# A change to a kernel

A Trainium2 kernel in Tile. Each change is traced through the code before it is run; then its result is given, and at the end why.

## The inputs

From the reference program:

~~~python
D_MODEL = 1024
BATCH = 1
SEQ = 512
DEPTH = 2
GRID_W = 64
CTX_LEN = 256
RET_HEADS = 4
RET_QK_DIM = 64
RET_V_DIM = 128
RET_CHUNK = 128
ATT_HEADS = 4
ATT_KV_HEADS = 2
ATT_HEAD_DIM = 128
ATT_BLOCK = 128
ROPE_THETA = 10000.0
POOL_WINDOWS = (2, 4, 8, 16)
POOL_GROUP_DIM = 128
N_BRANCH = 3
BRANCH_WIDTH = 512
FFN_DIM = 3584
N_EXPERTS = 8
TOP_K = 2
NORM_EPS = 1e-6
GN_EPS = 1e-5
RET_QK_WIDTH = RET_HEADS * RET_QK_DIM
RET_WIDTH = RET_HEADS * RET_V_DIM
ATT_Q_WIDTH = ATT_HEADS * ATT_HEAD_DIM
ATT_KV_WIDTH = ATT_KV_HEADS * ATT_HEAD_DIM
POOL_WIDTH = len(POOL_WINDOWS) * POOL_GROUP_DIM
IN_SPLITS = (RET_QK_WIDTH, RET_QK_WIDTH, RET_WIDTH, RET_WIDTH, ATT_Q_WIDTH, ATT_KV_WIDTH, ATT_KV_WIDTH, POOL_WIDTH, N_BRANCH * D_MODEL)
IN_WIDTH = sum(IN_SPLITS)
kernel_name = 'hybrid_retention_gqa_pool_moe_dit'
~~~

The reference program's inputs, by name, type and shape:

~~~text
x: float32 [1, 512, 1024]
c: float32 [1, 1024]
ctx: float32 [1, 256, 1024]
c_ctx: float32 [1024]
w_ada: float32 [2, 1024, 6144]
b_ada: float32 [2, 6144]
norm_mix: float32 [2, 1024]
norm_ffn: float32 [2, 1024]
w_in: float32 [2, 1024, 6144]
ret_decay: float32 [2, 2, 4]
ret_gn: float32 [2, 512]
attn_qn: float32 [2, 128]
attn_kn: float32 [2, 128]
pool_w: float32 [2, 4, 128, 128]
pool_scale: float32 [2, 512]
w_branch: float32 [2, 3, 512, 1024]
w_out: float32 [2, 1024, 1024]
ffn_w1: float32 [1, 1024, 3584]
ffn_w3: float32 [1, 1024, 3584]
ffn_w2: float32 [1, 3584, 1024]
moe_router: float32 [1, 1024, 8]
moe_router_b: float32 [1, 8]
moe_w1: float32 [1, 8, 1024, 3584]
moe_w3: float32 [1, 8, 1024, 3584]
moe_w2: float32 [1, 8, 3584, 1024]
final_norm: float32 [1024]
~~~

## The kernel

This version passes the check below. Parts that the changes do not touch are left out, as marked.

~~~python
import math
from contextlib import ExitStack
import numpy as np
import concourse.bass as bass
import concourse.tile as tile
from concourse import mybir
from concourse.bass import ds
from concourse._compat import with_exitstack
F32 = mybir.dt.float32
F32R = mybir.dt.float32r
BF = mybir.dt.bfloat16
I32 = mybir.dt.int32
U32 = mybir.dt.uint32
AF = mybir.ActivationFunctionType
OP = mybir.AluOpType
AX = mybir.AxisListType
PSUM = bass.MemoryType.PSUM
DRAM = bass.MemoryType.DRAM
D = 1024
L = 512
C = 256
T0 = L + C
KT = D // 128
F = 3584
FT = F // 128
NE = 8
EPS = 1e-6
# ... lines 28 to 33 left out
        self.nc, self.raws, self.raw_bufs = tc.nc, raws, raw_bufs
        self.items, self.halves, self.tiles = [], [], {}
        self.n_dma = self.n_split = self.n_used = 0
        self.pool, self.ahead, self.limit = None, 0, 0
        self.on_pool = ()
# ... lines 39 to 45 left out
    def stage(self, pool, ahead, limit):
        self.pool, self.ahead, self.limit = pool, ahead, limit
# ... lines 48 to 51 left out
    def pump(self, need=0):
        nc = self.nc
        top = min(max(self.n_used + self.ahead, self.n_used + need), self.limit, len(self.halves))
        while True:
            done = self.halves[self.n_split][0] if self.n_split < len(self.halves) else len(self.items)
            while self.n_dma < min(done + self.raw_bufs, len(self.items)):
                src = self.items[self.n_dma]
                t = self.raws[self.n_dma % len(self.raws)].tile([128, 2048], F32, name="raw")
                a = src.shape[1]
                nc.sync.dma_start(t.rearrange("p (a b) -> p a b", a=a), src)
                self.tiles[self.n_dma] = t
                self.n_dma += 1
            if self.n_split >= top:
                return
            i, v, use = self.halves[self.n_split]
            if use is not None:
                self.tiles["s", self.n_split] = use(self.tiles[i])
                self.n_split += 1
                continue
            r = v(self.tiles[i])
            a = r.shape[1]
            hi = self.pool.tile([128, 1024], F32R, name="wh")
            lo = self.pool.tile([128, 1024], F32R, name="wl")
            hv, lv = (z.rearrange("p (a b) -> p a b", a=a) for z in (hi, lo))
            nc.scalar.activation(hv, r, AF.Copy)
            (nc.gpsimd if self.n_split in self.on_pool else nc.vector).tensor_sub(lv, r, hv)
            self.tiles["s", self.n_split] = (hv, lv)
            self.n_split += 1
# ... lines 80 to 95 left out
):
    nc = tc.nc
    V, A, PE, G, SY = nc.vector, nc.scalar, nc.tensor, nc.gpsimd, nc.sync
    consts = ctx.enter_context(tc.tile_pool(name="consts", bufs=1, reuse_waits="tile"))
    rawp = ctx.enter_context(tc.tile_pool(name="rawp", bufs=2, reuse_waits="tile"))
    small = ctx.enter_context(tc.tile_pool(name="small", bufs=2, reuse_waits="tile"))
    vp = ctx.enter_context(tc.tile_pool(name="vecs", bufs=1, reuse_waits="tile"))
    dram = ctx.enter_context(tc.tile_pool(name="dram", bufs=1, space=DRAM, reuse_waits="tile"))
    def dump(name, ap):
        if dbg is not None and name in dbg:
            SY.dma_start(dbg[name], ap)
    ws = Stream(tc, [rawp], 2)
# ... lines 108 to 113 left out
    def ada_sum(li, j, nv):
        acc = {}
        def use(h):
            def fn(raw):
                if h == 0:
                    acc["t"] = st["adap"].tile([128, 2, 512], F32, name="acc")
# ... lines 120 to 140 left out
    for nm, c0, n in (("rq", 0, 2), ("rk", 2, 2), ("rv", 4, 4), ("rg", 8, 4), ("aq", 12, 4),
                      ("ak", 16, 2), ("av", 18, 2), ("u", 20, 4), ("g", 24, 24)):
# ... lines 143 to 145 left out
    ident = consts.tile([128, 128], F32, name="ident")
    lc0 = ExitStack()
    lcp = lc0.enter_context(tc.tile_pool(name="lcp", bufs=1, reuse_waits="tile"))
# ... lines 149 to 152 left out
    V.tensor_scalar(idp1, ident, 1.0, None, op0=OP.add)
    ones1 = consts.tile([128, 1], F32, name="ones1")
# ... lines 155 to 158 left out
    def rsqrt(out_ap, v, n, make=None):
# ... lines 160 to 162 left out
        V.tensor_scalar(s, v.bitcast(I32), 1, None, op0=OP.logical_shift_right)
        s2 = s if make else tl("t", I32)
# ... lines 165 to 170 left out
        for it in range(3):
# ... lines 172 to 178 left out
    def split(hi, lo, src):
        A.activation(hi, src, AF.Copy)
        V.tensor_sub(lo, src, hi)
# ... lines 182 to 192 left out
    st = {}
    later = []
# ... lines 195 to 197 left out
    def nothing():
# ... lines 199 to 203 left out
    AB = vp.tile([128, 2, 2, KT], F32, name="AB")
# ... lines 205 to 208 left out
    def modulation(li, which, norm_row, k0=0, k1=KT):
        for s in range(1 if which and li else 2):
            sh = mod[li][:, s, 24 * which + k0:24 * which + k1]
# ... lines 212 to 214 left out
    def ada_direct(j, raws, mid=None):
# ... lines 216 to 230 left out
    def ada_sum_unit(li, j, nv):
        def fn(hs):
            acc = hs[1]
# ... lines 234 to 245 left out
    class Mixer:
# ... lines 247 to 251 left out
        def proj(self, name, both):
            li = self.li
            def fn(hs):
                (wh, wl), = hs
                chunks = [(0, L), (L, T0)] if both or li == 0 else [(0, L)]
                for c0, c1 in chunks:
                    p = st["mm"].tile([128, 512], F32, name="mm")
                    pv = p[:, :c1 - c0]
# ... lines 260 to 330 left out
            p = st["s2"].tile([128, 2, 512], F32, name="s2")
# ... lines 332 to 343 left out
            p = st["s2"].tile([128, 2, 512], F32, name="s2")
# ... lines 345 to 352 left out
            p = st["s2"].tile([128, 2, 512], F32, name="s2")
# ... lines 354 to 357 left out
            p = st["s2"].tile([128, 2, 512], F32, name="s2")
# ... lines 359 to 361 left out
        def retention(self):
            li, T, mt = self.li, self.T, st["mt"]
            for pr in range(2):
# ... lines 365 to 382 left out
                for h in (2 * pr, 2 * pr + 1):
                    yield from self.wait(f"rv{h}", f"rg{h}")
                    r0 = 64 * (h % 2)
                    rows = slice(r0, r0 + 64)
# ... lines 387 to 415 left out
                    o = st["po"].tile([128, 512], F32, name="po")
                    prev = None
                    def scores(kts, q0, q1):
                        p = st["s2"].tile([128, 2, 512], F32, name="s2")
# ... lines 420 to 425 left out
                        for j, kt in enumerate(kts):
                            if q0 == 0 and kt >= 4:
                                d = dc[:, 128 - 128 * (kt - 4):128 - 128 * (kt - 4) + n]
                            else:
                                kk = kt if kt < 4 else kt - 4
# ... lines 431 to 433 left out
                            sh = mt([128, 512], F32R, "sh")
# ... lines 435 to 438 left out
                    def values(po, kts, s, n, first, last):
                        for j, kt in enumerate(kts):
                            sh, sl = s[j]
# ... lines 442 to 458 left out
                        p = st["s2"].tile([128, 2, 512], F32, name="s2")
# ... lines 460 to 467 left out
                    rb = self.spread(r, T // 128)
# ... lines 469 to 474 left out
        def attention(self):
            li, T, mt = self.li, self.T, st["mt"]
            kT, vt = {}, {}
            for kv in range(2):
# ... lines 479 to 485 left out
                rb = self.spread(self.rstd[f"ak{kv}"], 6)
                t = self.raw.pop(f"ak{kv}")
                V.tensor_mul(t, t, rb)
                hi = mt([128, T0], F32R, "akh")
                lo = mt([128, T0], F32R, "akl")
# ... lines 491 to 493 left out
                for h in (2 * kv, 2 * kv + 1):
# ... lines 495 to 501 left out
                    def probs(t):
# ... lines 503 to 505 left out
                        p = st["s2"].tile([128, 2, 512], F32, name="s2")
                        ts = slice(128 * t, 128 * t + 128)
# ... lines 508 to 512 left out
                        pv = p[:, :n // w, :w]
# ... lines 514 to 531 left out
                        p = st["s2"].tile([128, 2, 512], F32, name="s2")
# ... lines 533 to 592 left out
                p = st["s2"].tile([128, 2, 512], F32, name="s2")
# ... lines 594 to 601 left out
    def xv(k, c0, c1):
        return st["xl"][:, k, c0:c1] if c0 < L else st["xc"][:, k, c0 - L:c1 - L]
# ... lines 604 to 606 left out
    def merge_units(li, m):
        T = m.T
        chunks = m.chunks
        ph = f"merge{li}"
        for b in range(3):
            for mq in range(2):
                ws.add(w_branch[li, b].rearrange("(k p) m -> p k m", p=128)[:, :, 512 * mq:512 * mq + 512], V_BR)
                for hf in range(2):
                    def fn(hs, b=b, mq=mq, hf=hf):
# ... lines 616 to 625 left out
                        for q in range(2):
# ... lines 627 to 629 left out
                            for c0, c1 in chunks:
                                p = st["mm"].tile([128, 512], F32, name="mm")
                                pv = p[:, :c1 - c0]
                                for k in range(4):
                                    w0 = slice(128 * q, 128 * q + 128)
                                    PE.matmul(pv, wh[:, k, w0], yh[k][:, c0:c1], start=(k == 0), stop=False)
                                    PE.matmul(pv, wh[:, k, w0], yl[k][:, c0:c1], start=False, stop=False)
                                    PE.matmul(pv, wl[:, k, w0], yh[k][:, c0:c1], start=False, stop=(k == 3))
                                mixed = st["mixed"]
                                if b == 0:
                                    V.scalar_tensor_tensor(mixed[:, mt, c0:c1], gt[:, c0:c1], 1.0, pv, op0=OP.add, op1=OP.mult)
                                else:
                                    V.scalar_tensor_tensor(gt[:, c0:c1], gt[:, c0:c1], 1.0, pv, op0=OP.add, op1=OP.mult)
                                    (G if b == 1 else V).tensor_add(mixed[:, mt, c0:c1], mixed[:, mt, c0:c1], gt[:, c0:c1])
                            if b == 2:
                                A.activation(st["hh"][:, mt, :T], mixed[:, mt, :T], AF.Copy, scale=0.5)
                                V.scalar_tensor_tensor(st["hl"][:, mt, :T], mixed[:, mt, :T], 0.5, st["hh"][:, mt, :T], op0=OP.mult, op1=OP.subtract)
                    unit(ph, 1, fn)
    def out_units(li, m):
# ... lines 649 to 651 left out
        def part(mt, i):
            c0, c1, s = parts[i]
            wh, wl = kept[mt]
            p = st["mm"].tile([128, 512], F32, name="mm")
            pv = p[:, :c1 - c0]
            for k in range(KT):
                PE.matmul(pv, wh[:, k], st["hh"][:, k, c0:c1], start=(k == 0), stop=False)
                PE.matmul(pv, wh[:, k], st["hl"][:, k, c0:c1], start=False, stop=False)
                PE.matmul(pv, wl[:, k], st["hh"][:, k, c0:c1], start=False, stop=(k == KT - 1))
            xt = xv(mt, c0, c1)
# ... lines 662 to 667 stand in the diff
            for q in range(2):
                def fn(hs, mt=2 * mp + q):
                    kept[mt], = hs
                    part(mt, 0)
                unit(ph, 1, fn)
        def rest(hs):
            st["done"](0)
            for mt in range(KT):
                part(mt, 1)
            st["done"](1)
        unit(ph, 0, rest)
    def square_in(mt, c0, c1):
        if mt == 0:
            if c0 == 0:
                st["ssq"] = st["nrm"].tile([128, T0], F32, name="ssq")
            A.activation(st["ssq"][:, c0:c1], xv(0, c0, c1), AF.Square)
        else:
            q = st["nrm"].tile([128, L], F32, name="nt", bufs=3)[:, :c1 - c0]
            A.activation(q, xv(mt, c0, c1), AF.Square)
            V.tensor_add(st["ssq"][:, c0:c1], st["ssq"][:, c0:c1], q)
    def norm_part(s, wait=1, wait2=1):
        if s:
            later.extend([nothing] * wait + [norm_ctx])
            return
        got = []
        later.extend([nothing] * wait + [lambda: got.append(norm_stat())] + [nothing] * wait2 + [lambda: norm_lat(got[0])])
    def norm_stat():
        n = L // 128
        p = st["mm"].tile([128, 512], F32, name="mm")
        for j in range(n):
            PE.matmul(p[:, j:j + 1], st["ssq"][:, 128 * j:128 * j + 128], ones1, start=True, stop=True)
# ... lines 699 to 703 left out
    def norm_lat(r):
# ... lines 705 to 707 left out
        rb = st["ssq"][:, :L]
        A.activation(rb, p, AF.Copy)
        norm_scale(0, 0, L, rb)
    def wide():
        return st["nrm"].tile([128, L], F32, name="nt", bufs=3)[:, :C]
# ... lines 713 to 720 left out
    def norm_scale(s, c0, c1, p):
        for k in range(KT):
            t = st["nrm"].tile([128, L], F32, name="nt", bufs=3)[:, :c1 - c0]
# ... lines 724 to 726 left out
            sc, sh = AB[:, s, 0, k:k + 1], AB[:, s, 1, k:k + 1]
# ... lines 728 to 734 left out
    def ffn_units():
        def up(f, hs):
# ... lines 737 to 741 left out
            for c0, c1 in ((0, L), (L, T0)):
                ps = []
                for wh, wl in ((ah, al), (bh, bl)):
                    p = st["mm"].tile([128, 512], F32, name="mm")
                    pv = p[:, :c1 - c0]
# ... lines 747 to 757 left out
        def down(g, hs):
# ... lines 759 to 761 left out
            for mt, (s, c0, c1) in jobs:
                p = st["mm"].tile([128, 512], F32, name="mm")
                pv = p[:, :c1 - c0]
# ... lines 765 to 771 left out
                xt = xv(mt, c0, c1)
# ... lines 773 to 800 left out
    limits = {}
# ... lines 802 to 850 left out
    st["hS"] = dram.tile([L, D], F32, name="hS")
    st["acc"] = dram.tile([L + 128, D], F32, name="acc")
    st["lg"] = vp.tile([128, 4, NE], F32, name="lg")
    for li in range(2):
        T = T0 if li == 0 else L
# ... lines 856 to 863 left out
    hpool = hp0.enter_context(tc.tile_pool(name="hpool", bufs=1, reuse_waits="tile"))
# ... lines 865 to 867 left out
    wpool = wp0.enter_context(tc.tile_pool(name="wpool", bufs=4, reuse_waits="tile"))
    st["wpool"] = wpool
    st["adap"] = wp0.enter_context(tc.tile_pool(name="adap", bufs=2, reuse_waits="tile"))
    ws.stage(wpool, 3, limits["mix0"])
    with tc.tile_pool(name="start", bufs=1, reuse_waits="tile") as sp, tc.tile_pool(name="start_ps", bufs=8, space=PSUM, reuse_waits="tile") as mm:
# ... lines 873 to 878 left out
        raws = {}
# ... lines 880 to 882 left out
            r = rawp.tile([128, 2048], F32, name="raw") if (j, h) == (3, 0) else sp.tile([128, 2048], F32, name="araw", bufs=3)
# ... lines 884 to 894 left out
        A.dma_start(rdb, bass.AP(tensor=ret_decay.tensor, offset=ret_decay.offset, ap=[[0, 128], [1, 16]]))
# ... lines 896 to 900 left out
        V.tensor_scalar(scol, scol, 0.5, None, op0=OP.mult)
        ss = sp.tile([128, 6], F32, name="ss")
        xT = sp.tile([128, KT, T0], F32, name="xT0")
        def turn(t):
            junk = sp.tile([128, D], F32, name="junk")
            A.activation(junk, xtok[:, t], AF.Square, accum_out=ss[:, t:t + 1])
            for h in range(2):
                p = mm.tile([128, 512], F32, name="mm")
                pv = p.rearrange("p (k m) -> p k m", k=4)
# ... lines 910 to 934 left out
        rb = []
        u = xtok.rearrange("p a b -> p (a b)").rearrange("p (k t) -> p k t", k=KT)
        def spread_rr():
# ... lines 938 to 942 left out
            for k in range(KT):
                for s, (c0, c1) in enumerate(((0, L), (L, T0))):
                    V.tensor_mul(u[:, k, c0:c1], xT[:, k, c0:c1], rb[s])
        ada_direct(1, [raws[1, h] for h in range(2)], spread_rr)
        ada_sum_unit(0, 2, 2)([None, acc2])
        modulation(0, 0, R_NMIX, 0, 4)
        ws.pump()
        SY.dma_start(st["xsp"], xT)
        SY.dma_start(rope_t, tab[:, :2048].rearrange("p (a b) -> p a b", a=4))
        A.dma_start(ptab, tab[:, 2048:2112].rearrange("p (a b c) -> p a b c", a=4, b=2))
        A.dma_start(g2b, bass.AP(tensor=b_ada.tensor, offset=b_ada[1, 5 * D:6 * D].offset, ap=[[0, 128], [1, D]]))
        A.activation(lg2, rdb, AF.Exp)
        V.tensor_scalar(lgc, lg2, -1.0, None, op0=OP.mult)
        def norm0(k):
            for s, (c0, c1) in enumerate(((0, L), (L, T0))):
                sc, sh = AB[:, s, 0, k:k + 1], AB[:, s, 1, k:k + 1]
                A.activation(st["hh"][:, k, c0:c1], u[:, k, c0:c1], AF.Identity, bias=sh, scale=sc)
                if k % 4 == 3:
                    A.activation(u[:, k, c0:c1], u[:, k, c0:c1], AF.Identity, bias=sh, scale=sc)
                else:
                    V.tensor_scalar(u[:, k, c0:c1], u[:, k, c0:c1], sc, sh, op0=OP.mult, op1=OP.add)
            V.tensor_sub(st["hl"][:, k], u[:, k], st["hh"][:, k])
        for k in range(4):
            norm0(k)
        ada_direct(3, [raws[3, h] for h in range(2)])
        modulation(0, 0, R_NMIX, 4, 8)
        for k in range(4, 8):
            norm0(k)
    def router_setup():
        nrm = st["nrm"]
        rwt = nrm.tile([128, KT, NE], F32, name="rwt")
        A.dma_start(rwt, moe_router[0].rearrange("(k p) e -> p k e", p=128))
# ... lines 975 to 988 stand in the diff
        st["rb"] = nrm.tile([128, NE], F32, name="rb")
        V.tensor_add(st["rb"], rbt, p[:, :NE])
        st["rw"] = nrm.tile([128, KT, NE], F32, name="rw")
        V.tensor_tensor(st["rw"], rwt, AB[:, 0, 0, :, None].to_broadcast([128, KT, NE]), op=OP.mult)
        jp = nrm.tile([128, 128], F32, name="jp")
        G.iota(jp, pattern=[[1, 128]], base=0, channel_multiplier=-1, allow_small_or_imprecise_dtypes=True)
        V.tensor_scalar(upper, jp, 0.0, None, op0=OP.is_gt)
        V.memset(onesb, 1.0)
        G.iota(e8, pattern=[[1, NE]], base=0, channel_multiplier=0, allow_small_or_imprecise_dtypes=True)
        G.iota(slot, pattern=[[1, SL]], base=1, channel_multiplier=0, allow_small_or_imprecise_dtypes=True)
        G.iota(tp[:, 0:1], pattern=[[1, 1]], base=0, channel_multiplier=1, allow_small_or_imprecise_dtypes=True)
        V.tensor_scalar(tp[:, 1:2], tp[:, 0:1], float(L), None, op0=OP.add)
        V.memset(tok, 1.0)
        V.tensor_copy(tok[:, :, 0], tp[:, 0:1].to_broadcast([128, 4]))
# ... lines 1003 to 1005 left out
        zero = nrm.tile([128, D], F32, name="rowx", bufs=2)
        V.memset(zero, 0.0)
        A.dma_start(st["acc"][L:], zero)
    CAP, OVF = 128, 64
    SL = CAP + OVF
    upper = vp.tile([128, 128], BF, name="upper")
    onesb = vp.tile([128, 128], BF, name="onesb")
    e8 = vp.tile([128, NE], F32, name="e8")
    slot = vp.tile([128, SL], F32, name="slot")
    tp = vp.tile([128, 2], F32, name="tp")
# ... lines 1016 to 1057 stand in the diff
        ew = ExitStack()
        rawp2 = ew.enter_context(tc.tile_pool(name="rawp2", bufs=4, reuse_waits="tile"))
# ... lines 1060 to 1072 stand in the diff
        for j in range(2):
            V.tensor_tensor(sel[:, j], idf[:, :, j:j + 1].to_broadcast([128, 4, NE]), e8[:, None, :].to_broadcast([128, 4, NE]), op=OP.is_equal)
        selb = mo.tile([128, 4, NE], BF, name="selb")
        V.tensor_add(selb, sel[:, 0], sel[:, 1])
        rp = bank("tr")
        for t in range(4):
            o = rp[:, NE * t:NE * t + NE]
            for tt in range(t):
                PE.matmul(o, onesb, selb[:, tt], start=(tt == 0), stop=False)
# ... lines 1082 to 1096 stand in the diff
            ex = mo.tile([128, 4], F32, name="ex")
            V.tensor_sub(ex, top[:, :, 1], top[:, :, 0])
            A.activation(ex, ex, AF.Exp)
            V.tensor_scalar(wt[:, :, 0], ex, 1.0, None, op0=OP.add)
            V.reciprocal(wt[:, :, 0], wt[:, :, 0])
            V.tensor_mul(wt[:, :, 1], ex, wt[:, :, 0])
            wf = mo.tile([128, 2, 4, NE], F32, name="wf")
            for j in range(2):
                V.tensor_tensor(wf[:, j], sel[:, j], wt[:, :, j:j + 1].to_broadcast([128, 4, NE]), op=OP.mult)
            V.tensor_add(wf[:, 0], wf[:, 0], wf[:, 1])
            V.memset(wts, 0.0)
            for j in range(3):
# ... lines 1109 to 1122 stand in the diff
            for i, (s0, s1) in enumerate(parts):
                m = s1 - s0
                for t in range(4):
                    for q in (0, 2):
                        PE.matmul(p[:m, 6 * i:6 * i + 2], oh[:, t, s0:s1], tok[:, t, q:q + 2], start=(t + q == 0), stop=(t == 3 and q == 2))
            if wv is not None:
# ... lines 1129 to 1143 stand in the diff
                V.scalar_tensor_tensor(ii[:m, 1:2], tp[:m, 1:2], c[:m, 6:7], c[:m, 0:1], op0=OP.mult, op1=OP.add)
            return res if wv is None else (res, take_weights(got, 2, parts))
        def weigh_slots(p, c, step, oh, wv, parts):
            for i, (s0, s1) in enumerate(parts):
                for t in range(4):
                    PE.matmul(p[:s1 - s0, c + step * i:c + step * i + 4], oh[:, t, s0:s1], wv(t), start=(t == 0), stop=(t == 3))
        def take_weights(cs, c, parts):
            got = []
            for i, (s0, s1) in enumerate(parts):
                m = s1 - s0
                w = mx.tile([128, 2], F32, name=f"slw{i}", bufs=2)
                V.tensor_add(w[:m, 0:1], cs[i][:m, c:c + 1], cs[i][:m, c + 1:c + 2])
                V.tensor_add(w[:m, 1:2], w[:m, 0:1], cs[i][:m, c + 2:c + 3])
                got.append(w[:, 1:2])
            return got
        def gather(res):
            out_ = []
            for i, (m, ii) in enumerate(res):
                g = mx.tile([128, D], F32, name=f"gat{i}", tag=("gat", "yo")[i], bufs=1)
                G.indirect_dma_start(out=g[:m], out_offset=None, in_=hS,
                                     in_offset=bass.IndirectOffsetOnAxis(ap=ii[:m, 0:1], axis=0))
                out_.append(g)
            return out_
        def turn_rows(g, m, hi, lo, qs=None):
            w = 4 if m == 128 else 8
            for q in range(KT // w) if qs is None else qs:
                p = bank("tr")
                pv = p[:, :w * m].rearrange("p (k m) -> p k m", k=w)
# ... lines 1172 to 1178 stand in the diff
        def up3(p, W, xh, xl):
            for k in range(KT):
                wh, wl = W[k // 2][0][:, k % 2], W[k // 2][1][:, k % 2]
                PE.matmul(p, xh[:, k], wh, start=(k == 0), stop=False)
                PE.matmul(p, xl[:, k], wh, start=False, stop=False)
                PE.matmul(p, xh[:, k], wl, start=False, stop=(k == KT - 1))
        def turn_g(g, n, hi, lo):
            p = bank("tr")
            pv = p[:, :4 * n].rearrange("p (k m) -> p k m", k=4)
            for j in range(4):
                PE.transpose(pv[:, j], g[:n, 128 * j:128 * j + 128], ident[:n, :n])
            split(hi, lo, pv)
        def down3(y, W, gh, gl, first, last, order=None):
            for j, n in order or [(j, n) for j in range(4) for n in range(2)]:
                wh, wl = W[j]
                s = slice(512 * n, 512 * n + 512)
                PE.matmul(y[:, n], gh[:, j], wh[:, 0, s], start=first and j == 0, stop=False)
                PE.matmul(y[:, n], gl[:, j], wh[:, 0, s], start=False, stop=False)
                PE.matmul(y[:, n], gh[:, j], wl[:, 0, s], start=False, stop=last and j == 3)
        class Expert:
            def __init__(self, e):
                self.e = e
# ... lines 1201 to 1213 stand in the diff
                    turn_rows(self.rows[0], 128, self.xh, self.xl, [0])
                elif i == 3:
                    turn_rows(self.rows[0], 128, self.xh, self.xl, [1])
                else:
                    if e == 0:
                        p, parts = bank("tr"), [(0, 128), (128, SL)]
                        weigh_slots(p, 0, 4, self.oh, lambda t: wts[:, t, e], parts)
                        cs = [mx.tile([128, 8], F32, name=f"slc{i}", bufs=2) for i in range(2)]
                        for i, (s0, s1) in enumerate(parts):
                            V.tensor_copy(cs[i][:s1 - s0, :4], p[:s1 - s0, 4 * i:4 * i + 4])
                        self.w = take_weights(cs, 0, parts)
                    self.xo = mx.tile([128, KT, 128], F32R, name="xo", bufs=1)
                    turn_rows(self.rows[1], OVF, self.xo[:, :, :OVF], self.xo[:, :, OVF:])
        experts = [Expert(e) for e in range(NE)]
        halved = {}
        def fold(p, n):
            t = mx.tile([OVF, 512], F32, name="fold", bufs=1)
            A.activation(t[:, :n], p[OVF:, :n], AF.Copy)
            V.tensor_add(t[:, :n], t[:, :n], p[:OVF, :n])
            return t
        def up2(W, xo, tag):
            p = bank(tag)
# ... lines 1236 to 1241 left out
        def down2(y2, W, go, first, last):
            for j in range(4):
                for n in range(2):
                    for i, w in enumerate(W[j]):
                        PE.matmul(y2[:, n], go[:, j], w[:, 0, 512 * n:512 * n + 512], start=first and j == 0 and i == 0,
                                  stop=last and j == 3 and i == 1)
        def weigh(yo, y, f, s=slice(0, D)):
            V.scalar_tensor_tensor(yo, y, f, g2b[:, s], op0=OP.mult, op1=OP.mult)
        def finish(ex):
            (m, ii), f = ex.slots[0], ex.w[0]
            yo = mx.tile([128, D], F32, name="yo", tag="yo", bufs=1)
            weigh(yo, ex.y.rearrange("p a b -> p (a b)"), f)
            scatter(yo, 128, ii)
        def finish2(ex):
            (m, ii), f = ex.slots[1], ex.w[1]
            yo = mx.tile([OVF, D], F32, name="yo", tag="yo", bufs=1)
            for n in range(2):
                t = fold(ex.y2[:, n], 512)
                s = slice(512 * n, 512 * n + 512)
# ... lines 1261 to 1280 stand in the diff
                ex.y2 = banks("y2")
            down2(ex.y2, W2, go, ch == 0, ch == NCH - 1)
            if ch == NCH - 1:
                finish2(ex)
        def down_prev(W2, gh, gl):
            ex, ch = prev[:2]
            if ch == 0:
                ex.y = banks("y")
            down3(ex.y, W2, gh, gl, ch == 0, ch == NCH - 1)
            if ch == NCH - 1:
                finish(ex)
        def turn_prev():
            gh = mx.tile([128, 4, 128], F32R, name="gth", bufs=1)
            gl = mx.tile([128, 4, 128], F32R, name="gtl", bufs=1)
# ... lines 1295 to 1299 left out
        for e in range(NE):
            ex = experts[e]
            nxt = experts[e + 1] if e + 1 < NE else None
            count = nc.values_load(cnti[0:1, e:e + 1], min_val=0, max_val=L)
            for ch in range(NCH):
                W1 = ws.take(4)
                ws.pump()
                if nxt and ch == 1:
                    nxt.prep(0)
                a = bank("a")
# ... lines 1310 to 1360 left out
        with tc.If(most > SL):
            with tc.For_i(0, NE, 1) as ei:
# ... lines 1363 to 1367 left out
                for base in range(SL, L, 128):
                    with tc.If(ce > base):
                        sl2 = mx.tile([128, 128], F32, name="sl2")
                        V.tensor_scalar(sl2, slot[:, :128], float(base), None, op0=OP.add)
                        oh = slots_a(lambda t: pe_t[:, t:t + 1], sl2, 128)
                        rows = []
# ... lines 1374 to 1378 left out
                        for ch in range(NCH):
                            ps = []
# ... lines 1381 to 1383 left out
                                    r = rawp.tile([128, 2048], F32, name="raw")
# ... lines 1385 to 1402 left out
                                r = rawp.tile([128, 2048], F32, name="raw")
# ... lines 1404 to 1416 left out
            xp = rawp2.tile([128, 2048], F32, name="raw")
# ... lines 1418 to 1420 left out
        fj = rawp2.tile([128, 2048], F32, name="raw")
        fnb, junk = fj[:, :D], fj[:, D:]
        A.dma_start(fnb, bass.AP(tensor=final_norm.tensor, offset=final_norm.offset, ap=[[0, 128], [1, D]]))
        yhl = rawp2.tile([128, 2048], F32R, name="raw")
# ... lines 1425 to 1429 left out
        y2, y = banks("y2"), banks("y")
# ... lines 1431 to 1445 left out
        A.activation(xs[0], xs[0], AF.Copy, scale=rf[:, 0:1])
# ... lines 1447 to 1452 left out
    def mix_phase(li):
        m = mixers[li]
        T = m.T
        with tc.tile_pool(name="mix_mm", bufs=3, space=PSUM, reuse_waits="tile") as mm, tc.tile_pool(name="mix_s2", bufs=2, space=PSUM) as s2, \
                tc.tile_pool(name="mix_po", bufs=1, space=PSUM, reuse_waits="tile") as po:
# ... lines 1458 to 1460 left out
            st["my"] = my.enter_context(tc.tile_pool(name="my", bufs=1, side="right", reuse_waits="tile"))
            with tc.tile_pool(name="mx", bufs=1, side="right", reuse_waits="tile") as mx:
                def mt(shape, dt, name):
                    by = 4 * int(np.prod(shape[1:]))
                    if by <= 64:
                        return small.tile(shape, dt, name=name, bufs=2)
                    if by <= 2048:
                        return mx.tile(shape, dt, name=name, tag="t2", bufs=n2)
# ... lines 1469 to 1479 left out
            with tc.tile_pool(name="mg", bufs=1, side="right", reuse_waits="tile") as mg:
                st["mg"] = mg
                st["mixed"] = mg.tile([128, KT, T], F32, name="mixed")
                ws.stage(st["wpool"], 3 + li, limits[f"merge{li}"] + 3 + li)
                run(f"merge{li}")
                for b in range(3):
                    dump(f"y{b}_{li}", st["ysp", li][b])
            my.close()
            if li == 0:
                st["xrc"] = xc = ExitStack()
                st["xc"] = xc.enter_context(tc.tile_pool(name="xc", bufs=1, side="right", reuse_waits="tile")).tile([128, KT, C], F32, name="xc")
                SY.dma_start(st["xc"], st["xsp"][:, :, L:])
                st["nrm"] = xc.enter_context(tc.tile_pool(name="nrm0", bufs=1, side="right", reuse_waits="tile"))
            else:
                st["xrc"].close()
            xr = ExitStack()
            st["xr"] = xr
            st["xl"] = xr.enter_context(tc.tile_pool(name=f"xl{li}", bufs=1, side="right", reuse_waits="tile")).tile([128, KT, L], F32, name="xl")
            SY.dma_start(st["xl"], st["xsp"][:, :, :L])
            if li:
                st["nrm"] = xr.enter_context(tc.tile_pool(name="nrm1", bufs=1, side="right", reuse_waits="tile"))
            with tc.tile_pool(name="wo", bufs=5 - li, side="right", reuse_waits="tile") as wo:
                ws.stage(wo, 5, limits[f"out{li}"])
                if li == 0:
                    modulation(0, 1, R_NFFN)
# ... lines 1505 to 1511 stand in the diff
        return es, [es.enter_context(tc.tile_pool(name=n, bufs=b, reuse_waits="tile")) for n, b in pools]
    mix_phase(0)
    dump("x1l", st["xl"])
    wp0.close()
    wp0, (st["wpool"],) = open_left(("wpool_f", 5))
    ad0, (st["adap"],) = open_left(("adap_f", 2))
    st["accr"] = lambda t: [t[:, 1]] if t is not None else (lambda r: [r[:, 0], r[:, 1]])(st["adap"].tile([128, 2, 512], F32, name="acc"))
    with tc.tile_pool(name="ffn_mm", bufs=8, space=PSUM, reuse_waits="tile") as mm:
        st["mm"] = mm
        ws.stage(st["wpool"], 3, limits["mix1"])
        with tc.tile_pool(name="fp", bufs=1, side="right", reuse_waits="tile") as fp:
            st["fp"] = fp
            def done(s):
# ... lines 1525 to 1527 left out
            st["done"] = done
# ... lines 1529 to 1531 left out
        G.dma_start(st["xsp"], xv(slice(0, KT), 0, L))
        st["xr"].close()
    ad0.close()
    mix_phase(1)
    dump("x3l", st["xl"])
    wp0.close()
    hp0.close()
    lc0.close()
    if dbg is not None and "stop" in dbg:
        st["xr"].close()
# ... lines 1542 to 1546 left out
def tables():
# ... lines 1548 to 1553 left out
    pos = np.arange(L, dtype=f)
# ... lines 1555 to 1568 left out
def kernel(**inputs):
# ... lines 1570 to 1573 left out
    for name in INS + ["tab"]:
        a = tables() if name == "tab" else np.ascontiguousarray(inputs[name])
        arrays[f"in_{name}_dram"] = a
        args.append(nc.dram_tensor(f"in_{name}_dram", a.shape, mybir.dt.from_np(a.dtype), kind="ExternalInput").ap())
    args.append(nc.dram_tensor("out_0_dram", (1, L, D), F32, kind="ExternalOutput").ap())
# ... lines 1579 to 1582 left out
~~~

## The check

Each version is built for the chip and then run in the instruction-level simulator with its race detector on. The run must end, and the outputs must be finite and agree with the reference within bounds. A version can fail by a data race, a semaphore race, a deadlock, NaN or inf, wrong values, a read of memory that it has not written, or a refusal by the build. The simulator fills memory that was never written with NaN and refuses most reads of bytes that still belong to an earlier tile. Tile gives a tile its slot at its first write; tiles of one tag take their slots in the order in which the code first writes them, while other ready work may be reordered; a deadlock over slots is found when the kernel is built.

## Change 1, to the kernel above

~~~diff
--- before.py
+++ after.py
@@ -662,6 +662,13 @@
             V.scalar_tensor_tensor(xt, pv, mod[li][:, s, 16 + mt:17 + mt], xt, op0=OP.mult, op1=OP.add)
             if li == 0:
                 square_in(mt, c0, c1)
+            else:
+                if mt == 0 and c0 == 0:
+                    st["ssq"] = st["nrm"].tile([128, L], F32, name="ssq")
+                q = st["ssq"][:, c0:c1] if mt == 0 else st["nrm"].tile([128, L // 2], F32, name="nt", bufs=2)
+                A.activation(q, xt, AF.Square)
+                if mt:
+                    V.tensor_add(st["ssq"][:, c0:c1], st["ssq"][:, c0:c1], q)
             hook()
         for mp in range(4):
             add_cols(w_out[li], 256 * mp)
@@ -975,14 +982,11 @@
         rbt = nrm.tile([128, NE], F32, name="rbt")
         A.dma_start(rbt, bass.AP(tensor=moe_router_b.tensor, offset=moe_router_b.offset, ap=[[0, 128], [1, NE]]))
         modulation(1, 1, R_NFFN)
-        st["abrow"] = []
-        for w in range(2):
-            p = st["s2"].tile([128, 2, 512], F32, name="s2")
-            for k in range(KT):
-                PE.transpose(p[:, k // 4, (k % 4) * 128:(k % 4) * 128 + 128], AB[:, 0, w, k:k + 1].to_broadcast([128, 128]), ident)
-            r = nrm.tile([128, D], F32, name=f"abrow{w}")
-            A.activation(r.rearrange("p (a b) -> p a b", a=2), p, AF.Copy)
-            st["abrow"].append(r)
+        p = st["s2"].tile([128, 2, 512], F32, name="s2")
+        for k in range(KT):
+            PE.transpose(p[:, k // 4, (k % 4) * 128:(k % 4) * 128 + 128], AB[:, 0, 0, k:k + 1].to_broadcast([128, 128]), ident)
+        st["arow"] = nrm.tile([128, D], F32, name="arow")
+        A.activation(st["arow"].rearrange("p (a b) -> p a b", a=2), p, AF.Copy)
         p = st["mm"].tile([128, 512], F32, name="mm")
         for k in range(KT):
             PE.matmul(p[:, :NE], AB[:, 0, 1, k:k + 1].to_broadcast([128, 128]), rwt[:, k], start=(k == 0), stop=(k == KT - 1))
@@ -1016,42 +1020,37 @@
     tok = vp.tile([128, 4, 4], BF, name="tok")
     top = vp.tile([128, 4, 8], F32, name="top")
     idx = vp.tile([128, 4, 8], U32, name="idx")
-    def router_half(i):
+    def router_half(i, s2, lp, mid=None):
         nrm, lg = st["nrm"], st["lg"]
-        if i == 0:
-            st["lp"] = st["po"].tile([128, 512], F32, name="po")
-        lp = st["lp"]
-        ss = small.tile([128, 2], F32, name="rss")
-        ps, xr = [], []
-        for j in range(2):
-            t = 2 * i + j
-            p = st["s2"].tile([128, 2, 512], F32, name="s2")
+        ts = 2 * i, 2 * i + 1
+        xr = [xv(slice(0, KT), 128 * t, 128 * t + 128) for t in ts]
+        for j, t in enumerate(ts):
             for k in range(KT):
-                PE.transpose(p[:, k // 4, (k % 4) * 128:(k % 4) * 128 + 128], xv(k, 128 * t, 128 * t + 128), ident)
-            junk = nrm.tile([128, D], F32, name="rowh", bufs=2)
-            A.activation(junk.rearrange("p (a b) -> p a b", a=2), p, AF.Square, accum_out=ss[:, j:j + 1])
-            for k in range(KT):
-                PE.matmul(lp[:, NE * t:NE * t + NE], xv(k, 128 * t, 128 * t + 128), st["rw"][:, k], start=(k == 0), stop=(k == KT - 1))
-            ps.append(p)
+                PE.matmul(lp[:, NE * j:NE * j + NE], xr[j][:, k], st["rw"][:, k], start=(k == 0), stop=(k == KT - 1))
+            if j == 0:
+                for jj, tt in enumerate(ts):
+                    PE.matmul(lp[:, 64 + jj:65 + jj], st["ssq"][:, 128 * tt:128 * tt + 128], ones1, start=True, stop=True)
         v = small.tile([128, 2], F32, name="rvar")
-        V.tensor_scalar(v, ss, 1.0 / D, EPS, op0=OP.mult, op1=OP.add)
+        V.tensor_scalar(v, lp[:, 64:66], 1.0 / D, EPS, op0=OP.mult, op1=OP.add)
         r = small.tile([128, 2], F32, name="rrs")
         rsqrt(r, v, 2)
-        hs = [nrm.tile([128, D], F32, name="rowh", bufs=2) for _ in range(2)]
+        ps = []
         for j in range(2):
-            V.tensor_mul(hs[j], ps[j].rearrange("p a b -> p (a b)"), st["abrow"][0])
-        for j in range(2):
-            t = 2 * i + j
-            V.scalar_tensor_tensor(lg[:, t], lp[:, NE * t:NE * t + NE], r[:, j:j + 1], st["rb"], op0=OP.mult, op1=OP.add)
+            ps.append(s2())
+            for k in range(KT):
+                PE.transpose(ps[j][:, k // 4, (k % 4) * 128:(k % 4) * 128 + 128], xr[j][:, k], ident)
+        for j, t in enumerate(ts):
+            V.scalar_tensor_tensor(lg[:, t], lp[:, NE * j:NE * j + NE], r[:, j:j + 1], st["rb"], op0=OP.mult, op1=OP.add)
             V.max(top[:, t], lg[:, t])
             V.max_index(idx[:, t], top[:, t], lg[:, t])
-        for j in range(2):
-            t = 2 * i + j
-            V.scalar_tensor_tensor(hs[j], hs[j], r[:, j:j + 1], st["abrow"][1], op0=OP.mult, op1=OP.add)
-            SY.dma_start(st["hS"][128 * t:128 * t + 128], hs[j])
+        def row(j):
+            h = nrm.tile([128, D], F32, name="rowh", bufs=2)
+            V.scalar_tensor_tensor(h, ps[j].rearrange("p a b -> p (a b)"), r[:, j:j + 1], st["arow"], op0=OP.mult, op1=OP.mult)
+            SY.dma_start(st["hS"][128 * ts[j]:128 * ts[j] + 128], h)
             x_ = nrm.tile([128, D], F32, name="rowx", bufs=2)
             A.activation(x_.rearrange("p (a b) -> p a b", a=2), ps[j], AF.Copy)
-            SY.dma_start(st["acc"][128 * t:128 * t + 128], x_)
+            SY.dma_start(st["acc"][128 * ts[j]:128 * ts[j] + 128], x_)
+        return row
     def moe():
         es = ExitStack()
         mo = es.enter_context(tc.tile_pool(name="mo", bufs=1, reuse_waits="tile"))
@@ -1060,13 +1059,19 @@
         wm = ew.enter_context(tc.tile_pool(name="wm", bufs=13, reuse_waits="tile"))
         pa = es.enter_context(tc.tile_pool(name="pa", bufs=1, space=PSUM, reuse_waits="tile"))
         ws.raws, ws.raw_bufs = [rawp2, rawp2, rawp, rawp, rawp2, rawp2], 6
-        ws.stage(wm, 5, limits["moe"])
-        ws.on_pool = range(ws.n_split, ws.n_split + 6, 2)
+        es.enter_context(tc.manual_schedule())
+        n0 = ws.n_dma
+        ws.raws = [rawp2 if (i - n0) % 6 < 4 else rawp for i in range(6)]
+        ws.stage(wm, 0, limits["moe"])
+        ws.pump()
         def bank(tag):
             return pa.tile([128, 512], F32, name=tag)
         def banks(tag):
             return pa.tile([128, 2, 512], F32, name=tag)
         hS, acc, lg = st["hS"], st["acc"], st["lg"]
+        ws.ahead = 1
+        ws.pump()
+        row = router_half(1, (lambda it=iter(("y2", "y")): banks(next(it))), bank("z"))
         idf = mo.tile([128, 4, 2], F32, name="idf")
         V.tensor_copy(idf, idx[:, :, 0:2])
         sel = mo.tile([128, 2, 4, NE], F32, name="sel")
@@ -1082,15 +1087,15 @@
             PE.matmul(o, upper, selb[:, t], start=(t == 0), stop=True)
         for t in range(4):
             PE.matmul(rp[:, 4 * NE:5 * NE], onesb, selb[:, t], start=(t == 0), stop=(t == 3))
+        row(0)
         pos = mo.tile([128, 4, NE], F32, name="pos")
         V.scalar_tensor_tensor(pos, rp[:, :4 * NE].rearrange("p (t e) -> p t e", e=NE), 1.0, selb, op0=OP.add, op1=OP.mult)
         cnt = mo.tile([128, NE + 1], F32, name="cnt")
         cnti = mo.tile([128, NE + 1], I32, name="cnti")
+        V.tensor_copy(cnt[:, :NE], rp[:, 4 * NE:5 * NE])
         def counts():
-            V.tensor_copy(cnt[:, :NE], rp[:, 4 * NE:5 * NE])
             V.tensor_reduce(cnt[:, NE:], cnt[:, :NE], axis=AX.X, op=OP.max)
             V.tensor_copy(cnti, cnt)
-        counts()
         wts = mo.tile([128, 4, NE, 4], BF, name="wts")
         def weights():
             wt = mo.tile([128, 4, 2], F32, name="wt")
@@ -1109,14 +1114,17 @@
                 V.tensor_copy(wts[:, :, :, j], wf[:, 0])
                 if j < 2:
                     V.tensor_sub(wf[:, 0], wf[:, 0], wts[:, :, :, j])
-        st["xr"].close()
-        mx = ew.enter_context(tc.tile_pool(name="moex", bufs=1, side="right", reuse_waits="tile"))
-        def slots_a(posv, slotv, n):
-            oh = mx.tile([128, 4, SL], BF, name="oh")
+        mx = None
+        def open_mx():
+            nonlocal mx
+            st["xr"].close()
+            mx = ew.enter_context(tc.tile_pool(name="moex", bufs=1, side="right", reuse_waits="tile"))
+        def slots_a(posv, slotv, n, pool=None):
+            oh = (pool or mx).tile([128, 4, SL], BF, name="oh")
             for t in range(4):
                 V.tensor_scalar(oh[:, t, :n], slotv[:, :n], posv(t), None, op0=OP.is_equal)
             return oh
-        def slots_b(oh, n, rows, wv=None):
+        def slots_b(oh, n, rows, wv=None, pool=None):
             p = bank("tr")
             parts = [(0, min(n, 128))] + ([(128, n)] if n > 128 else [])
             res, got = [], []
@@ -1129,15 +1137,17 @@
                 weigh_slots(p, 2, 6, oh, wv, parts)
             for i, (s0, s1) in enumerate(parts):
                 m = s1 - s0
-                c = mx.tile([128, 8], F32, name=f"slc{i}", bufs=2)
+                c = (pool or mx).tile([128, 8], F32, name=f"slc{i}", bufs=1 if pool else 2)
                 w = 2 if wv is None else 6
                 V.tensor_copy(c[:m, :w], p[:m, 6 * i:6 * i + w])
                 got.append(c)
             for i, (s0, s1) in enumerate(parts):
                 m = s1 - s0
-                ii = mx.tile([128, 2], I32, name=f"sli{i}", bufs=2)
+                ii = (pool or mx).tile([128, 2], I32, name=f"sli{i}", bufs=1 if pool else 2)
                 V.tensor_copy(ii[:m, 0:1], got[i][:m, 0:1])
                 res.append((m, ii))
+            if pool:
+                open_mx()
             rows.extend(gather(res))
             for (m, ii), c in zip(res, got):
                 V.tensor_scalar(c[:m, 6:7], c[:m, 1:2], -1.0, 1.0, op0=OP.mult, op1=OP.add)
@@ -1172,7 +1182,11 @@
                 for k in range(w):
                     kk = w * q + k
                     PE.transpose(pv[:, k], g[:m, 128 * kk:128 * kk + 128], ident[:m, :m])
-                split(hi[:, w * q:w * q + w], lo[:, w * q:w * q + w], pv)
+                for k in range(w):
+                    kk = w * q + k
+                    sh = AB[:, 0, 1, kk:kk + 1]
+                    A.activation(hi[:, kk], pv[:, k], AF.Identity, bias=sh)
+                    V.scalar_tensor_tensor(lo[:, kk], pv[:, k], sh, hi[:, kk], op0=OP.add, op1=OP.subtract)
         def scatter(y, m, ii):
             G.indirect_dma_start(out=acc, out_offset=bass.IndirectOffsetOnAxis(ap=ii[:m, 1:2], axis=0),
                                  in_=y[:m], in_offset=None, compute_op=OP.add)
@@ -1201,13 +1215,13 @@
             def prep(self, i):
                 e = self.e
                 if i == 0:
-                    self.oh = slots_a(lambda t: pos[:, t, e:e + 1], slot, SL)
+                    self.oh = slots_a(lambda t: pos[:, t, e:e + 1], slot, SL, None if e else st["nrm"])
                 elif i == 1:
                     self.rows = []
                     if e:
                         self.slots, self.w = slots_b(self.oh, SL, self.rows, lambda t: wts[:, t, e])
                     else:
-                        self.slots = slots_b(self.oh, SL, self.rows)
+                        self.slots = slots_b(self.oh, SL, self.rows, None, mo)
                 elif i == 2:
                     self.xh = mx.tile([128, KT, 128], F32R, name="xh", bufs=2)
                     self.xl = mx.tile([128, KT, 128], F32R, name="xl", bufs=2)
@@ -1261,20 +1275,23 @@
                 V.scalar_tensor_tensor(yo[:, s], t, f[:m], g2b[:m, s], op0=OP.mult, op1=OP.mult)
             scatter(yo, m, ii)
         for i in range(5):
-            experts[0].prep(i)
-            if i == 1:
-                weights()
-                ws.pump()
             if i == 4:
                 ws.ahead = 13
                 ws.pump()
                 ws.ahead = 5
+            experts[0].prep(i)
+            if i == 0:
+                row(1)
+            if i == 1:
+                counts()
+                weights()
+                ws.ahead = 5
+                ws.pump()
         def turn_ovf(g2):
             go = mx.tile([128, 4, 128], F32R, name="go", tag="go", bufs=1)
             turn_g(g2, OVF, go[:, :, :OVF], go[:, :, OVF:])
             return go
         prev = None
-        es.enter_context(tc.manual_schedule())
         def down_ovf(W2, go):
             ex, ch = prev[:2]
             if ch == 0:
@@ -1505,7 +1522,11 @@
                     st["done"] = lambda i: norm_part(i, *((1, 1), (0, 0))[i])
                 else:
                     later.extend([nothing] * 3 + [router_setup])
-                    st["done"] = lambda i: later.extend([nothing, lambda: router_half(0)]) if i == 0 else router_half(1)
+                    def half0():
+                        row = router_half(0, lambda: st["s2"].tile([128, 2, 512], F32, name="s2"), st["po"].tile([128, 512], F32, name="po"))
+                        row(0)
+                        row(1)
+                    st["done"] = lambda i: later.extend([nothing, half0]) if i == 0 else None
                 run(f"out{li}")
     def open_left(*pools):
         es = ExitStack()
~~~

### Trace

1. Hunks, in order.
- `part`: for li = 1, squares of the new x are summed into `ssq` [128,512], with temporaries under tag `nt` [128,256], both in `st["nrm"]`.
- `router_setup`: two `abrow` rows become one `arow` (scale only).
- `router_half`: takes its PSUM source and `lp` as arguments, gets the sum of squares by matmul with `ones1`, and returns `row(j)`.
- `moe` head: `manual_schedule` moves to the front, raws are rebuilt, pumps are staged, and half 1 of the router runs here on banks `y2`, `y`, `z`.
- Counts: the `cnt` copy is separated from `counts`, and `row(0)` comes before `pos`.
- `open_mx` is new. It closes `st["xr"]` and opens `moex`. `slots_a` and `slots_b` take a `pool`.
- `turn_rows`: the shift is added per k block.
- `prep` for e = 0: `oh` goes in `st["nrm"]`, `slc`/`sli` in `mo`.
- The start loop is reordered, and `done` for li = 1 is rewritten.

2. `ssq` for li = 1. `mt == 0 and c0 == 0` makes the tile, and `q = st["ssq"][:, c0:c1] if mt == 0` writes each column range before any add. The temporary is 256 wide, so the parts must be 256 wide. The `parts` line is left out, but `done(0)` followed by half 0 (tokens 0 to 255) agrees with halves of 256. The later reads `ssq[:, 128*tt:...]` for tt = 0, 1 follow `done(0)`, and tt = 2, 3 follow `rest`. Each is written under that name first.

3. Router sums. `lp[:, 64:66]` is filled by two one-column matmuls with start and stop, after the j = 0 logits group has closed and before the j = 1 group opens. The Trainium skill, on PSUM, says that `first_mm` clears bits and not data, so finished columns keep their values. VectorE reads `lp` as one PSUM input beside `EPS` immediates. In the `lg` line, `lp` is the only PSUM tensor; `r` and `st["rb"]` are in SBUF. Legal.

4. Is the shift lost from hS? `row` writes x·r·a, and `turn_rows` adds `AB[:, 0, 1, kk:kk+1]` after the transpose, where d is on partitions. For m = 128, w = 4 and kk runs 0..3 then 4..7. For m = 64, w = 8 and kk runs 0..7. `hi = pv + sh`, `lo = (pv + sh) - hi`. The values match the old rows. Empty slots get the shift too, as before. The router bias `st["rb"]` still contains the shift through its own matmul. Closed.

5. Raw ring. With n0 = `ws.n_dma`, entry i is rawp2 when (i − n0) mod 6 < 4. DMA number n0 uses index n0 mod 6, so the first four use rawp2 (bufs 4) and the next two rawp (bufs 2). At `ahead` 0, `pump` issues up to `done + 6` DMAs and returns at `n_split >= top` without splitting. `ahead = 1` then makes one split. Each pool holds exactly its share of the six.

6. PSUM tags in the head, now in program order. Half 1 takes `z`, then `y2`, `y` for `ps[0]`, `ps[1]`. `rp` takes `tr`, and its readers are the `pos` line and `V.tensor_copy(cnt[:, :NE], ...)`. Both come before prep(1) asks for `tr` in `slots_b`. That is why the copy left `counts`. `row(0)` drains `y2`, and `row(1)`, after prep(0), drains `y`. Neither is wanted again before the expert loop. No cycle here.

7. Lifetimes around `open_mx`. `st["nrm"]` for li = 1 is `xr.enter_context(tc.tile_pool(name="nrm1", ...))`, so `st["xr"].close()` ends both `xl1` and `nrm1`. Users before it:
- half 1 reads `xl`, `ssq`, `rw`, `rb`;
- `row(0)` and `row(1)` read `arow` and use `rowh`, `rowx`.
`row(1)` runs at i = 0, and `open_mx` runs inside prep(1). These close in time. `slc`/`sli` for e = 0 are in `mo`, because they are read after `open_mx` by `gather`, the `V.tensor_scalar(c[:m, 6:7]...` line and later scatters. Those are correct.

8. `oh` for expert 0. prep(0) writes it with `slots_a(..., slot, SL, None if e else st["nrm"])`, a [128,4,192] bf16 tile of 1536 bytes per partition in `nrm1`. prep(1) reads it in the `tok` matmuls, then calls `open_mx()`. Is that the last read? No. prep(4) keeps `if e == 0:` with `weigh_slots(p, 0, 4, self.oh, lambda t: wts[:, t, e], parts)`. With `wv=None` for e = 0, the weighting was not done in prep(1); it waits until `weights()` has run. So eight PE matmuls read `oh` after its pool has been closed and `moex` opened on the same side.

9. Does anything write over that region between? After `open_mx`, prep(1) gathers into `gat0` and into the tag `yo` (4 KiB each). prep(2) and prep(3) fill `xh` and `xl` (tags of 2 × 4 KiB each). All belong to `mx`, opened where `xl1` (8·512·4 = 16 KiB) and `nrm1` stood. `mx` reserves at least 4+4+8+8+4 (`xo`) +2 (`fold`) +2+2 (`gth`, `gtl`) +2 (`go`) = 36 KiB plus its own `oh`, and `nrm1` begins 16 KiB into the region. The exact address of `oh` inside `nrm1` cannot be formed from the printed lines, but a large overlap of the pools is clear.

10. How does it show? A tile's release depends on all its accessors, so the release of `oh` has to follow the prep(4) matmuls. A `mx` tile over those bytes must wait for that release (`reuse_waits="tile"`). Suppose it is `xh`: ScalarE's `A.activation(hi[:, kk], ...)` in prep(2) waits for PE's `weigh_slots` in prep(4). Under `manual_schedule`, now entered before all this, PE has to pass the transposes of prep(2) and prep(3) first. These use bank `tr` with bufs = 1, and that bank is freed only when the blocked ScalarE read is done. That is a cycle. Suppose it is `gat0`: the gather waits for `weigh_slots`, while PE's transposes of `rows[0]` in prep(2) wait for the gather. Also a cycle. If the release were instead taken at the close of the pool, the same matmuls would read bytes that another tile owns, which is a refused read. If every overlapping tile were first written after the matmuls, as `xo` is, nothing would happen.

11. Remaining places. The overflow loop calls `slots_a(..., sl2, 128)` with `mx` set by then. `slots_b` with `pool=None` keeps `bufs=2`. `ws.pump` with `ahead = 13` now precedes prep(4), and `wm` has 13 slots, so the splits can issue. The gather reads `hS` after both `row` DMAs, an order that is tracked through DRAM. No second fault.

12. Weighing. The deciding access is `self.oh` in prep(4), which lives in a pool closed in prep(1). With releases tied to all accessors and program order fixed, the expected form is a slot wait that never clears, found when the kernel is built. Next comes a refused read of reused bytes. A pass needs a lucky placement.

Verdict before the run: it deadlocks (chance of passing: 14 in 100).

### Result

The version deadlocked.

~~~text
DeadlockException: Deadlock detected!
Tile raw_18464 (needed by I-18465, InstDMACopy from kernel.py::61) is waiting for a slot of tag 'raw' (without tag= or offset=, a tile's tag is its name) of pool 'rawp2' (bufs=4); all of that tag's slots are held by raw_18228, raw_18230, raw_18232, raw_18234.
If the tiles on a line above must be live at the same time, raise bufs= for their tag or give some of them another tag.
  line 1600, in kernel: with tile.TileContext(nc) as tc:
~~~

## Trying a fix

Steps 8 and 10 found it. raw_18464 needs one of rawp2's 4 slots; raw_18228 to raw_18234 are the head's four loads, likely held because splits queue behind prep(2)'s blocked ScalarE work. Rebuilding `oh` in `mx` at prep(4) removes the late read without enlarging `mo`.

~~~diff
--- before.py
+++ after.py
@@ -1231,4 +1231,5 @@
                 else:
                     if e == 0:
+                        self.oh = slots_a(lambda t: pos[:, t, e:e + 1], slot, SL)
                         p, parts = bank("tr"), [(0, 128), (128, SL)]
                         weigh_slots(p, 0, 4, self.oh, lambda t: wts[:, t, e], parts)
~~~

The last read of the `nrm1` copy becomes the `tok` matmuls, before `open_mx`, so no tile of `mx` waits on prep(4) for that copy. `pos` and `slot` are unchanged, so the rebuilt mask is equal. It uses tag `oh` that experts 1 to 7 already need in `mx`, adding no space. The remaining risk is a second wait in left-out lines, or a space or value fault hidden by the deadlock; the cycle explains the message well, so a pass is likely. Chance of passing: 76 in 100.

The patched version passed the check.

The pass bears out steps 8 and 10: with the late read off the `nrm1` copy, the order can be built. It does not show which tile of `moex` blocked first, nor that prep(2) held the splits, which the try marks as likely. The patch cures the fault and keeps the change's early router half; it repeats four VectorE compares. Keeping `oh` in `mo` would also take it out of the closed pool, if there is room for its 1536 bytes per partition there. The patched version was not run on a chip.

## Why change 1 failed

The rule comes from the code and from Tile's release behaviour: a tile's space is free only after all its accessors, wherever its pool's close stands in the code. Before the change `st["xr"].close()` came ahead of every slot tile, and expert 0's `oh` was allocated in `mx`, which stays open past prep(4), so its deferred read touched no bytes of a closed pool.

On a chip. The build stops while the instructions are being ordered, so no program exists and nothing reaches a chip.

The trace in hindsight. The trace's verdict was right. Step 8 decided it: prep(4) reads `oh` after its pool is closed, and step 10 turned that into an ordering cycle found at build time. The counts hold: 1536 bytes for `oh`, eight matmuls, and 4+4+8+8+4+2+2+2+2 = 36 KiB for the listed `moex` tags.

The result settles the choice left open in step 10 between a cycle, a refused read and a lucky placement. It does not settle whether `xh` or `gat0` was the blocked tile. The overlap in step 9 and the 256-wide parts in step 2 rested on lines left out. Step 11 found no second fault, and the patched version, which changes only which copy of `oh` prep(4) reads, agrees.

To carry over. When a change moves a pool's close or puts a tile into a pool about to close, follow that tile to its last reader, deferred branches such as `if e == 0:` included; under a fixed schedule a reader after the close can stall the pool opened in its place, and the message may name a distant tag.
